# A change to a kernel

A Trainium2 kernel in Tile. Each change is traced through the code before it is run; then its result is given, and at the end why.

## The inputs

From the reference program:

~~~python
D_MODEL = 1024
BATCH = 1
SEQ = 256
DEPTH = 1
CHUNK = 64
Q_BLOCK = 128
MEM_LEN = 256
MEM_HEADS = 4
MEM_DIM = D_MODEL // MEM_HEADS
FOX_DIM = 64
FOX_W = D_MODEL // 4
FOX_HEADS = FOX_W // FOX_DIM
DIFF_QK_DIM = 32
DIFF_V_DIM = 2 * DIFF_QK_DIM
DIFF_W = D_MODEL // 4
DIFF_HEADS = DIFF_W // DIFF_V_DIM
HGRN_DIM = 128
HGRN_W = D_MODEL - FOX_W - DIFF_W
HGRN_HEADS = HGRN_W // HGRN_DIM
MIX_W = FOX_W + DIFF_W + HGRN_W
IN_SIZES = (FOX_W, FOX_W, FOX_W, FOX_HEADS, DIFF_W, DIFF_W, DIFF_W, HGRN_W, HGRN_W, HGRN_W, HGRN_W)
IN_W = sum(IN_SIZES)
N_EXPERTS = 16
N_GROUPS = 4
EXPERTS_PER_GROUP = N_EXPERTS // N_GROUPS
TOP_K = 2
EXPERT_FF = D_MODEL // 2
ALPHA = (2 * DEPTH) ** 0.25
BETA = (8 * DEPTH) ** -0.25
LN_EPS = 1e-5
kernel_name = 'hybrid_fox_diff_hgrn2_moe_encoder'
_drawn_inputs = setup_inputs
def setup_inputs(seed: int = 0) -> dict:
    key = jax.random.key(seed)
    ks = jax.random.split(key, 26)
    f32 = jnp.float32
    def nrm(k, shape, scale):
        return jax.random.normal(k, shape, f32) * scale
    d = D_MODEL
    return {
        'x': nrm(ks[0], (BATCH, SEQ, d), 1.0),
        'mem': nrm(ks[1], (BATCH, MEM_LEN, d), 1.0),
        'ln_in_g': 1.0 + nrm(ks[2], (d,), 0.02),
        'ln_in_b': nrm(ks[3], (d,), 0.02),
        'w_in': nrm(ks[4], (DEPTH, d, IN_W), d ** -0.5),
        'fox_fb': jax.random.uniform(ks[5], (DEPTH, FOX_HEADS), f32, 1.0, 3.0),
        'lam_q1': nrm(ks[6], (DEPTH, DIFF_QK_DIM), 0.1),
        'lam_k1': nrm(ks[7], (DEPTH, DIFF_QK_DIM), 0.1),
        'lam_q2': nrm(ks[8], (DEPTH, DIFF_QK_DIM), 0.1),
        'lam_k2': nrm(ks[9], (DEPTH, DIFF_QK_DIM), 0.1),
        'diff_norm_g': 1.0 + nrm(ks[10], (DEPTH, DIFF_V_DIM), 0.02),
        'hgrn_lb': nrm(ks[11], (DEPTH, HGRN_W), 0.1),
        'hgrn_norm_g': 1.0 + nrm(ks[12], (DEPTH, HGRN_DIM), 0.02),
        'w_out': nrm(ks[13], (DEPTH, MIX_W, d), BETA * MIX_W ** -0.5),
        'mem_wq': nrm(ks[14], (DEPTH, d, d), d ** -0.5),
        'mem_wk': nrm(ks[15], (DEPTH, d, d), d ** -0.5),
        'mem_wv': nrm(ks[16], (DEPTH, d, d), d ** -0.5),
        'mem_wo': nrm(ks[17], (DEPTH, d, d), BETA * d ** -0.5),
        'router_w': nrm(ks[18], (d, N_EXPERTS), d ** -0.5),
        'router_b': nrm(ks[19], (N_EXPERTS,), 0.01),
        'w1': nrm(ks[20], (DEPTH, N_EXPERTS, d, EXPERT_FF), d ** -0.5),
        'w3': nrm(ks[21], (DEPTH, N_EXPERTS, d, EXPERT_FF), d ** -0.5),
        'w2': nrm(ks[22], (DEPTH, N_EXPERTS, EXPERT_FF, d), BETA * EXPERT_FF ** -0.5),
        'ln_g': 1.0 + nrm(ks[23], (DEPTH, 3, d), 0.02),
        'ln_b': nrm(ks[24], (DEPTH, 3, d), 0.02),
    }
def setup_inputs(seed=0):
    import zlib
    import numpy as np
    out = dict(_drawn_inputs(seed))
    spreads = {}
    factors = {'lam_q1': 2.692,
     'lam_k1': 2.687,
     'lam_k2': 8.0,
     'diff_norm_g': 3.487,
     'hgrn_norm_g': 3.507}
    for name, (base, spread) in spreads.items():
        noise = np.random.default_rng([zlib.crc32(name.encode()), seed]).standard_normal(out[name].shape)
        drawn = base * np.exp(spread * noise) if base else spread * noise
        out[name] = jnp.asarray(drawn.astype(out[name].dtype))
    for name, factor in factors.items():
        out[name] = (out[name] * factor).astype(out[name].dtype)
    return out
~~~

## The kernel

This version passes the check below. Parts that the changes do not touch are left out, as marked.

~~~python
import math
from contextlib import ExitStack
import concourse.bass as bass
import concourse.tile as tile
from concourse import mybir
from concourse.masks import make_identity
from concourse._compat import with_exitstack
F32 = mybir.dt.float32
F32R = mybir.dt.float32r
BF = mybir.dt.bfloat16
I32 = mybir.dt.int32
AF = mybir.ActivationFunctionType
OP = mybir.AluOpType
AX = mybir.AxisListType
PSUM = bass.MemoryType.PSUM
P = 128
T = 256
D = 1024
KT = 8
NE = 16
FF = 512
CAP = 64
ALPHA = 2.0 ** 0.25
IALPHA = 1.0 / ALPHA
EPS = 1e-5
LAM_INIT = 0.2
NEG = -1e30
SLOT = 8 * 260
@with_exitstack
def encoder_kernel(
    ctx: ExitStack,
    tc: tile.TileContext,
    x, mem, ln_in_g, ln_in_b, w_in, fox_fb, lam_q1, lam_k1, lam_q2, lam_k2,
# ... lines 34 to 37 left out
):
    nc = tc.nc
    V, S, G, TE = nc.vector, nc.scalar, nc.gpsimd, nc.tensor
    def tap(name, ap):
        if dbg is not None and name in dbg:
            nc.sync.dma_start(dbg[name], ap)
    x, mem, w_in, w_out = x[0], mem[0], w_in[0], w_out[0]
    mem_wq, mem_wk, mem_wv, mem_wo = mem_wq[0], mem_wk[0], mem_wv[0], mem_wo[0]
    w1, w3, w2 = w1[0], w3[0], w2[0]
    out = out[0]
    const = ctx.enter_context(tc.tile_pool(name="const", bufs=1))
    small = ctx.enter_context(tc.tile_pool(name="small", bufs=4))
    keep = ctx.enter_context(tc.tile_pool(name="keep", bufs=1))
    ringa = ctx.enter_context(tc.tile_pool(name="ringa", bufs=1))
    p1 = ctx.enter_context(tc.tile_pool(name="p1", bufs=4, space=PSUM))
    p2 = ctx.enter_context(tc.tile_pool(name="p2", bufs=2, space=PSUM))
    ws = ctx.enter_context(tc.tile_pool(name="ws", bufs=1))
    xa_ctx = ExitStack()
    xa = xa_ctx.enter_context(tc.tile_pool(name="xa", bufs=1))
    mix_ctx = ExitStack()
    mix = mix_ctx.enter_context(tc.tile_pool(name="mix", bufs=1, side="right"))
    NA, NB_, NC_ = 3, 5, 5
    cnt = [0]
    class Ring:
        def __init__(self, slots):
            self.slots, self.pos = slots, 0
        def next(self):
            pool, tag = self.slots[self.pos % len(self.slots)]
            self.pos += 1
            cnt[0] += 1
            return pool.tile([P, SLOT], F32, tag=tag, name=f"w_{cnt[0]}")
    ring = Ring([(ringa, f"wa{i}") for i in range(NA)])
    def t8(dt=F32):
        cnt[0] += 1
        return xa.tile([P, KT, T], dt, tag="t8", name=f"t8_{cnt[0]}", bufs=6)
    def sm(shape, name, dt=F32):
        cnt[0] += 1
        return small.tile(shape, dt, tag=f"sm_{'_'.join(map(str, shape))}_{dt}", name=f"{name}_{cnt[0]}")
    def ps1(name):
        cnt[0] += 1
        return p1.tile([P, 512], F32, tag="p1", name=f"{name}_{cnt[0]}")
    def ps2(name):
        cnt[0] += 1
        return p2.tile([P, 1024], F32, tag="p2", name=f"{name}_{cnt[0]}")
    xz = keep.tile([P, 2, D], F32, tag="xz", name="xz")
    for tb in range(2):
        nc.sync.dma_start(xz[:, tb, :], x[tb * P:(tb + 1) * P, :])
    vecs = const.tile([66, P], F32, tag="vecs", name="vecs")
    S.dma_start(vecs[0:8, :], ln_in_g.rearrange("(a p) -> a p", p=P))
    S.dma_start(vecs[8:16, :], ln_in_b.rearrange("(a p) -> a p", p=P))
    S.dma_start(vecs[16:40, :], ln_g[0].rearrange("l (a p) -> (l a) p", p=P))
    S.dma_start(vecs[40:64, :], ln_b[0].rearrange("l (a p) -> (l a) p", p=P))
    S.dma_start(vecs[64:65, :], hgrn_norm_g)
    S.dma_start(vecs[65:66, 0:64], diff_norm_g)
    S.dma_start(vecs[65:66, 64:128], diff_norm_g)
    def load_w(src, c0, n):
        t = ring.next()
        nc.sync.dma_start(
            t[:, :KT * n].rearrange("p (k n) -> p k n", k=KT),
            src[:, c0:c0 + n].rearrange("(k p) n -> p k n", p=P),
        )
        return t, n
    S.preload_act_table_set("natural_log_exp_and_others")
    ident = const.tile([P, P], F32, tag="ident", name="ident")
    make_identity(nc, ident)
    identb = const.tile([P, P], BF, tag="identb", name="identb")
    make_identity(nc, identb)
    epsc = const.tile([P, 2], F32, tag="epsc", name="epsc")
    G.memset(epsc[:, 0:1], EPS)
    G.memset(epsc[:, 1:2], EPS * IALPHA * IALPHA)
    rowU = mix.tile([P, 2, P], F32, tag="rowU", name="rowU")
    G.memset(rowU, 1.0)
    G.affine_select(out=rowU[:, 0, :], in_=rowU[:, 0, :], compare_op=OP.is_ge, fill=0.0,
                    base=0, pattern=[[1, P]], channel_multiplier=-1)
    rowG = mix.tile([P, 2, P], F32, tag="rowG", name="rowG")
# ... lines 113 to 115 left out
    foxm = mix.tile([P, 2, 2, P], BF, tag="foxm", name="foxm")
# ... lines 117 to 120 left out
    dfm = mix.tile([P, 3, P], BF, tag="dfm", name="dfm")
# ... lines 122 to 124 left out
    LEVELS = [128, 64, 32, 16, 8, 4, 2]
    lmask = {}
    for B in LEVELS:
        h = B // 2
        m = mix.tile([P, P // B, B], BF, tag=f"lm{B}", name=f"lm{B}")
# ... lines 130 to 136 left out
    ones_seg = mix.tile([P, 8, 64], BF, tag="ones_seg", name="ones_seg")
    G.memset(ones_seg, 1.0)
    G.memset(ones_seg[:, :, 0:1], 0.0)
    strict = const.tile([P, 2, P], BF, tag="strict", name="strict")
# ... lines 141 to 143 left out
    iota1 = const.tile([P, CAP], F32, tag="iota1", name="iota1")
    G.iota(iota1, pattern=[[1, CAP]], base=1, channel_multiplier=0,
           allow_small_or_imprecise_dtypes=True)
    tiew = const.tile([P, 4], F32, tag="tiew", name="tiew")
    G.iota(tiew, pattern=[[-1, 4]], base=4, channel_multiplier=0,
           allow_small_or_imprecise_dtypes=True)
    iota16 = const.tile([P, NE], F32, tag="iota16", name="iota16")
    G.iota(iota16, pattern=[[1, NE]], base=0, channel_multiplier=0,
           allow_small_or_imprecise_dtypes=True)
    rw = const.tile([P, KT, 32], F32, tag="rw", name="rw")
    G.memset(rw, 0.0)
    G.dma_start(rw[:, :, 0:NE], router_w.rearrange("(k p) e -> p k e", p=P))
    rb = const.tile([P, NE], F32, tag="rb", name="rb")
    G.dma_start(rb, router_b.unsqueeze(0).to_broadcast([P, NE]))
    fb = const.tile([P, 4], F32, tag="fb", name="fb")
    G.dma_start(fb, fox_fb.to_broadcast([P, 4]))
    lamv = const.tile([P, 4, 32], F32, tag="lamv", name="lamv")
    for i, a in enumerate((lam_q1, lam_k1, lam_q2, lam_k2)):
        G.dma_start(lamv[:, i, :], a.to_broadcast([P, 32]))
    vc = const.tile([P, 66], F32, tag="vc", name="vc")
    vps = ps1("vps")
    TE.transpose(vps[:, :66], vecs, ident[:66, :66])
    V.tensor_copy(vc, vps[:, :66])
    dg8 = const.tile([P, 1], F32, tag="dg8", name="dg8")
    V.tensor_scalar_mul(dg8, vc[:, 65:66], 1.0 - LAM_INIT)
    def gcol(ln, kt):
        return vc[:, kt:kt + 1] if ln < 0 else vc[:, 16 + 8 * ln + kt:17 + 8 * ln + kt]
    def bcol(ln, kt):
        return vc[:, 8 + kt:9 + kt] if ln < 0 else vc[:, 40 + 8 * ln + kt:41 + 8 * ln + kt]
    def bcast_rows(ln, gb):
        for i in range(2):
            src = (ln_in_g, ln_in_b)[i].unsqueeze(0) if ln < 0 else (ln_g, ln_b)[i][0, ln:ln + 1, :]
            row = keep.tile([1, D], F32, tag="row", name=f"row{ln}_{i}")
            G.dma_start(row, src)
            G.partition_broadcast(gb[:, i, :], row)
        return gb
    def rsqrt(dst, v, eps_ap, eps, n):
        l = sm([P, n], "rs_l")
        S.activation(l, v, AF.Ln, bias=eps_ap)
        S.activation(dst, l, AF.Exp, scale=-0.5)
        a = sm([P, n], "rs_a")
        V.scalar_tensor_tensor(a, v, eps, dst, op0=OP.add, op1=OP.mult)
        V.tensor_mul(a, a, dst)
        V.tensor_scalar(a, a, -0.5, 1.5, op0=OP.mult, op1=OP.add)
        V.tensor_mul(dst, dst, a)
    def ln_norm(z, eps_i, eps, chunk=512):
        n = D // chunk
        st = sm([P, n, 6], "st")
        for c in range(n):
            V.bn_stats(st[:, c, :], z[:, c * chunk:(c + 1) * chunk])
        mv = sm([P, 2], "mv")
        V.bn_aggr(mv, st)
        r = sm([P, 1], "rstd")
        rsqrt(r, mv[:, 1:2], epsc[:, eps_i:eps_i + 1], eps, 1)
        V.tensor_scalar(z, z, mv[:, 0:1], r, op0=OP.subtract, op1=OP.mult)
    def do_split(full, a, k0, k1, c0, c1):
        hi, lo = a
        S.copy(hi[:, k0:k1, c0:c1], full)
        V.tensor_sub(lo[:, k0:k1, c0:c1], full, hi[:, k0:k1, c0:c1].bitcast(F32))
    def to_T(src, ln, a, tb, full=None, raw=False):
        c0, c1 = tb * P, (tb + 1) * P
        for half in range(2):
            k0, k1 = half * 4, half * 4 + 4
            ps = ps1("tr")
            for kt in range(k0, k1):
                TE.transpose(ps[:, (kt - k0) * P:(kt - k0 + 1) * P], src[:, kt * P:(kt + 1) * P], ident)
            if full is None:
                cnt[0] += 1
                f = ws.tile([P, 4, P], F32, tag="tf", name=f"tf_{cnt[0]}", bufs=2)
            else:
                f = full[:, k0:k1, c0:c1]
            if raw:
                i = ps.rearrange("p (k t) -> p k t", k=4)
                if half == 0:
                    S.copy(f, i)
                else:
                    V.tensor_copy(f, i)
            else:
                for kt in range(k0, k1):
                    if half == 0:
                        S.activation(f[:, kt - k0, :], ps[:, (kt - k0) * P:(kt - k0 + 1) * P], AF.Identity,
                                     scale=gcol(ln, kt), bias=bcol(ln, kt))
                    else:
                        V.tensor_scalar(f[:, kt - k0, :], ps[:, (kt - k0) * P:(kt - k0 + 1) * P],
                                        gcol(ln, kt), bcol(ln, kt), op0=OP.mult, op1=OP.add)
            if a is not None:
                do_split(f, a, k0, k1, c0, c1)
    def split_w(wt):
        t, n = wt
        cnt[0] += 1
        wh = ws.tile([P, SLOT], F32R, tag="wh", name=f"wh_{cnt[0]}", bufs=2)
        wl = ws.tile([P, SLOT], F32R, tag="wl", name=f"wl_{cnt[0]}", bufs=2)
        for half in range(2):
            sl = slice(half * 4 * n, (half + 1) * 4 * n)
            S.copy(wh[:, sl], t[:, sl])
            V.tensor_sub(wl[:, sl], t[:, sl], wh[:, sl].bitcast(F32))
        return tuple(a[:, :KT * n].rearrange("p (k n) -> p k n", k=KT) for a in (wh, wl))
    def proj_a(o, w, cb, a):
        wh, wl = w
        ah, al = a
        c = slice(cb * P, (cb + 1) * P)
        for kt in range(KT):
            TE.matmul(o, wh[:, kt, c], ah[:, kt, :], start=(kt == 0), stop=False)
            TE.matmul(o, wh[:, kt, c], al[:, kt, :], start=False, stop=False)
        for kt in range(KT):
            TE.matmul(o, wl[:, kt, c], ah[:, kt, :], start=False, stop=(kt == KT - 1))
    def proj_b(o, w, tb, a, order=range(KT)):
        wh, wl = w
        ah, al = a
        c = slice(tb * P, (tb + 1) * P)
        order = list(order)
        for kt in order:
            TE.matmul(o, ah[:, kt, c], wh[:, kt, :], start=(kt == order[0]), stop=False)
            TE.matmul(o, al[:, kt, c], wh[:, kt, :], start=False, stop=False)
        for kt in order:
            TE.matmul(o, ah[:, kt, c], wl[:, kt, :], start=False, stop=(kt == order[-1]))
    LOGEXP, SILU = "natural_log_exp_and_others", "silu_and_others"
    def preload(name):
        tc.keep_in_program_order(S.preload_act_table_set(name))
    def pair():
        return t8(F32R), t8(F32R)
    def act(dt=F32R):
        cnt[0] += 1
        return ws.tile([P, KT, T], dt, tag="act", name=f"act_{cnt[0]}", bufs=2)
    jobs = []
    n_load, n_split = [0], [0]
    def add_job(src, c0, n, fn):
        jobs.append([src, c0, n, fn, None])
    def ahead(loads, splits):
        while n_load[0] < min(loads, len(jobs)):
            j = jobs[n_load[0]]
            j[4] = load_w(*j[:3])
            n_load[0] += 1
        while n_split[0] < min(splits, len(jobs)):
            j = jobs[n_split[0]]
            j[4] = split_w(j[4])
            n_split[0] += 1
    done = [0]
    def run(n=1):
        for _ in range(n):
            i = done[0]
            ahead(i + 4, i + 2)
            jobs[i][3](jobs[i][4])
            done[0] += 1
    def rows2(t):
        return t.rearrange("p k t -> p (k t)").rearrange("p (b c) -> p b c", b=2)
    def job_a(dst, a, evac):
        def fn(w):
            ps = ps1("pa")
            for cb in range(2):
                proj_a(ps[:, cb * T:(cb + 1) * T], w, cb, a)
            evac(dst, ps.rearrange("p (a t) -> p a t", a=2))
        return fn
    def job_b(dst, a, evac):
        def fn(w):
            ps = ps1("pb")
            for tb in range(2):
                proj_b(ps[:, tb * 256:(tb + 1) * 256], w, tb, a)
            evac(dst, ps.rearrange("p (a t) -> p a t", a=2))
        return fn
    def silu(dst, src):
        S.activation(dst, src, AF.Silu)
# ... lines 306 to 310 left out
    hc = mix.tile([P, 4, T], F32, tag="hc", name="hc")
# ... lines 312 to 314 left out
    fq = mix.tile([P, 2, T], F32, tag="fq", name="fq")
    fk = mix.tile([P, 2, T], F32, tag="fk", name="fk")
    fv = mix.tile([P, 2, 256], F32, tag="fv", name="fv")
    dq = mix.tile([P, 2, T], F32, tag="dq", name="dq")
    dk = mix.tile([P, 2, T], F32, tag="dk", name="dk")
    dv = mix.tile([P, 2, 256], F32, tag="dv", name="dv")
    lf = sm([P, 2, 4], "lf")
    def w6(name, dt=F32):
        cnt[0] += 1
        return mix.tile([P, 1536], dt, tag="w6", name=f"{name}_{cnt[0]}", bufs=4)
# ... lines 325 to 346 left out
    def job_fv(w):
        for tb in range(2):
            ps = ps1("fv")
            proj_b(ps[:, :260], w, tb, hT)
            V.tensor_copy(fv[:, tb, :], ps[:, :256])
            V.tensor_add(lf[:, tb, :], ps[:, 256:260], fb)
        fe = sm([P, 2, 4], "fe")
        S.activation(fe, lf, AF.Abs)
        S.activation(fe, fe, AF.Exp, scale=-1.0)
        S.activation(fe, fe, AF.Ln, bias=1.0)
        V.scalar_tensor_tensor(lf, lf, 0.0, fe, op0=OP.min, op1=OP.subtract)
    mv_holder = []
    def job_mv(i):
        def fn(w):
            if not mv_holder:
                mv_holder.append(rows2(t8()))
            job_b(mv_holder[0][:, :, 256 * i:256 * i + 256], memT, V.tensor_copy)(w)
        return fn
    def job_mk(i):
        return job_a(kT[:, 2 * i:2 * i + 2, :], memT, S.copy)
# ... lines 367 to 382 left out
    def res_jobs(wsrc, a, order):
        zp = []
        def half(i, tb, w):
            if not zp:
                zp.extend([ps2("z0"), ps2("z1")])
            c = slice(256 * i, 256 * i + 256)
            proj_b(zp[tb][:, c], w, tb, a, order)
            V.scalar_tensor_tensor(xz[:, tb, c], zp[tb][:, c], IALPHA, h[:, tb, c],
                                   op0=OP.mult, op1=OP.add)
        hold = []
        def job(i):
            def fn(w):
                if i < 2:
                    half(i, 0, w)
                    half(i, 1, w)
                elif i == 2:
                    half(2, 0, w)
                    hold.append(w)
                else:
                    half(3, 0, w)
                    half(2, 1, hold[0])
                    half(3, 1, w)
# ... lines 405 to 409 left out
    yTs, h1T, at, qT = [], [], [], []
# ... lines 411 to 414 left out
    def job_mq(i):
        def fn(w):
            if not qT:
                qT.append(t8())
            job_a(qT[0][:, 2 * i:2 * i + 2, :], h1T, S.copy)(w)
        return fn
# ... lines 421 to 423 left out
    h = keep.tile([P, 2, D], F32, tag="h", name="h")
    mt = rows2(t8())
    for tb in range(2):
        nc.sync.dma_start(mt[:, tb, :], mem[tb * P:(tb + 1) * P, :])
    ahead(2, 0)
    for tb in range(2):
        to_T(mt[:, tb, :], 0, memT, tb, raw=True)
    ahead(3, 1)
    gb = bcast_rows(-1, rows2(t8()))
    for tb in range(2):
# ... lines 434 to 436 left out
    for tb in range(2):
# ... lines 438 to 442 left out
    A = hA[:, :1024].rearrange("p (n t) -> p n t", n=8)
    A01 = hA[:, 1024:1536].rearrange("p (n t) -> p n t", n=4)
    G.memset(hA[:, :1024], 0.0)
    def bc(ap, n):
        return ap.to_broadcast(list(ap.shape[:-1]) + [n])
    def apply_level(Sps, mask):
        V.copy_predicated(A, mask.bitcast(mybir.dt.int16).unsqueeze(1).to_broadcast([P, 8, P]),
                          Sps.rearrange("p (n t) -> p n t", n=8))
    def level_x(B):
        X = w6(f"X{B}")[:, :1024]
# ... lines 453 to 478 left out
    def hgrn_diag():
        sp = ps2("Sd")
        kf, qf = (a.rearrange("p a t -> p (a t)") for a in (hk, hq))
        for n in range(8):
            c = slice(n * P, (n + 1) * P)
            TE.matmul(sp[:, c], kf[:, c], qf[:, c], start=True, stop=True)
        apply_level(sp, identb)
    def hgrn_256():
        X = level_x(256)
        sp1 = ps1("S256")
        for n in range(4):
            TE.matmul(sp1[:, n * P:(n + 1) * P], X[:, n * T:n * T + P], X[:, n * T + P:(n + 1) * T],
                      start=True, stop=True)
        S.copy(A01, sp1.rearrange("p (n t) -> p n t", n=4))
    def hgrn_level(B):
        X = level_x(B)
        sp = ps2(f"S{B}")
        for n in range(8):
            c = slice(n * P, (n + 1) * P)
            TE.matmul(sp[:, c], X[:, c], X[:, c], start=True, stop=True)
        apply_level(sp, lmask[B])
    def hgrn_out(tb):
# ... lines 501 to 519 left out
        for n in range(4):
            TE.transpose(pt[:, n * P:(n + 1) * P], yo[:, n * P:(n + 1) * P], ident)
        V.tensor_scalar(yT[:, 4:8, tb * P:(tb + 1) * P], pt.rearrange("p (n t) -> p n t", n=4),
                        vc[:, 64:65], None, op0=OP.mult)
    def softmax_rows(ps_view, dst_view, nh, scale, name):
        mx = sm([P, nh], name + "mx")
        V.reduce_max(mx, ps_view, axis=AX.X)
        nm = sm([P, nh], name + "nm")
        V.tensor_scalar_mul(nm, mx, -scale)
        se = sm([P, nh], name + "se")
        for i in range(nh):
            S.activation(dst_view[:, i], ps_view[:, i], AF.Exp, scale=scale,
                         bias=nm[:, i:i + 1], accum_out=se[:, i:i + 1])
        r = sm([P, nh], name + "r")
        V.reciprocal(r, se)
        return r
    fox = {}
    def fox_bias():
        L = w6("L").rearrange("p (h a t) -> p h a t", h=4, a=3)
        for hd in range(4):
            G.tensor_scalar(L[:, hd, 0:2, :], rowU, lf[:, 0, hd:hd + 1], None, op0=OP.mult)
            G.tensor_scalar(L[:, hd, 2, :], rowU[:, 0, :], lf[:, 1, hd:hd + 1], None, op0=OP.mult)
        fox["L"] = L
        PT = w6("PT")
        fox["PT0"] = PT[:, :1024].rearrange("p (h t) -> p h t", h=4)
        fox["PT1"] = PT[:, 1024:1536].rearrange("p (h t) -> p h t", h=4)
    def fox_block(tb):
        L, PT0, PT1 = fox["L"], fox["PT0"], fox["PT1"]
        ns = P * (tb + 1)
        psl = ps2("fl")
        tq = slice(tb * P, (tb + 1) * P)
        banks = [psl[:, par * 512:par * 512 + 2 * ns] for par in range(2)]
        for par in range(2):
            bv = banks[par]
            mrhs = foxm[:, :, 1, :] if tb == 0 else foxm.rearrange("p a b t -> p (a b t)")
            TE.matmul(bv if tb else bv.rearrange("p (a t) -> p a t", a=2), identb, mrhs,
                      start=True, stop=False)
        for pr in range(2):
            for par in range(2):
                rows = slice(64 * par, 64 * par + 64)
                TE.matmul(banks[par][:, pr * ns:(pr + 1) * ns], fq[rows, pr, tq], fk[rows, pr, :ns],
                          start=False, stop=False)
# ... lines 562 to 576 left out
        V.reduce_max(mx, psv, axis=AX.X)
# ... lines 578 to 586 left out
        for hh in range(4):
            V.tensor_scalar(pv[:, hh, :], pv[:, hh, :], r[:, hh:hh + 1], None, op0=OP.mult)
        for sb in range(tb + 1):
            pt = ps1("fpt")
            for hh in range(4):
                TE.transpose(pt[:, hh * P:(hh + 1) * P], pv[:, hh, sb * P:(sb + 1) * P], ident)
            ptv = pt.rearrange("p (h t) -> p h t", h=4)
            if sb == 0:
# ... lines 595 to 597 left out
    def fox_out():
        PT0, PT1 = fox["PT0"], fox["PT1"]
        for pr in range(2):
            py = ps1("fy")
            for par in range(2):
                hd, hh = 2 * pr + par, 2 * par + pr
                o = py[64 * par:64 * par + 64, :T]
                TE.matmul(o, fv[:, 0, hd * 64:(hd + 1) * 64], PT0[:, hh, :], start=True, stop=False)
                TE.matmul(o[:, P:T], fv[:, 1, hd * 64:(hd + 1) * 64], PT1[:, hh, :],
                          start=False, stop=True)
            V.tensor_copy(yT[:, pr, :], py[:, :T])
    DSC = 32 ** -0.5
    dst = {}
    def diff_prep():
        lp = sm([P, 2, 32], "lp")
        V.tensor_mul(lp[:, 0, :], lamv[:, 0, :], lamv[:, 1, :])
        V.tensor_mul(lp[:, 1, :], lamv[:, 2, :], lamv[:, 3, :])
        ls = sm([P, 2], "ls")
        V.reduce_sum(ls, lp, axis=AX.X)
        S.activation(ls, ls, AF.Exp)
        lam = sm([P, 1], "lam")
        V.scalar_tensor_tensor(lam, ls[:, 0:1], LAM_INIT, ls[:, 1:2], op0=OP.add, op1=OP.subtract)
        dst["lam"] = lam
    def diff_head(hd):
        lam = dst["lam"]
        j, hj = hd // 2, hd % 2
        psl = ps2("dl")
        for m in range(2):
            TE.matmul(psl[:, m * 512:m * 512 + 384], identb, dfm.rearrange("p a t -> p (a t)"),
                      start=True, stop=False)
        for m in range(2):
            i = 2 * hj + m
            rows = slice(32 * i, 32 * i + 32)
            bv = psl[:, m * 512:m * 512 + 384]
            TE.matmul(bv[:, 0:128], dq[rows, j, 0:128], dk[rows, j, 0:128],
                      start=False, stop=False, tile_position=(32 * i, 0))
            TE.matmul(bv[:, 128:384], dq[rows, j, 128:256], dk[rows, j, :],
                      start=False, stop=True, tile_position=(32 * i, 0))
        e = w6("de")[:, :768].rearrange("p (m c) -> p m c", m=2)
        psv = psl.rearrange("p (m c) -> p m c", m=2)
        rr = []
        for tb in range(2):
            c = slice(0, 128) if tb == 0 else slice(128, 384)
            rr.append(softmax_rows(psv[:, :, c], e[:, :, c], 2, DSC, f"d{tb}"))
        for tb in range(2):
            c = slice(0, 128) if tb == 0 else slice(128, 384)
            r2 = sm([P, 1], "r2")
            V.tensor_mul(r2, rr[tb][:, 1:2], lam)
            V.tensor_scalar(e[:, 1, c], e[:, 1, c], r2, None, op0=OP.mult)
            V.scalar_tensor_tensor(e[:, 0, c], e[:, 0, c], rr[tb][:, 0:1], e[:, 1, c],
                                   op0=OP.mult, op1=OP.subtract)
        dT = w6("dT")[:, :384]
        pt = ps1("dpt")
        for q, c0 in enumerate((0, 128, 256)):
            TE.transpose(pt[:, q * P:(q + 1) * P], e[:, 0, c0:c0 + P], ident)
        S.copy(dT, pt[:, :384])
        dyp = ps1("dy")
        rows = slice(64 * hj, 64 * hj + 64)
        o = dyp[rows, :T]
        TE.matmul(o, dv[:, 0, hd * 64:(hd + 1) * 64], dT[:, 0:256], start=True, stop=False)
        TE.matmul(o[:, P:T], dv[:, 1, hd * 64:(hd + 1) * 64], dT[:, 256:384],
                  start=False, stop=True)
        if hj == 0:
            dst[j] = w6("dy")
        S.copy(dst[j][rows, :T], o)
    def diff_norm(j):
        sq = dst[j]
        y, s2 = sq[:, :T], sq[:, 1024:1024 + T]
        V.tensor_mul(s2, y, y)
        pm = ps1("dms")
        TE.matmul(pm[:, :T], blk1, s2, start=True, stop=True)
        ms, rs, a = sq[:, 256:512], sq[:, 512:768], sq[:, 768:1024]
        V.tensor_scalar_add(ms, pm[:, :T], EPS)
# ... lines 671 to 673 left out
        V.tensor_mul(a, a, rs)
        V.tensor_scalar(a, a, -0.5, 1.5, op0=OP.mult, op1=OP.add)
        V.tensor_mul(rs, rs, a)
        V.scalar_tensor_tensor(yT[:, 2 + j, :], y, dg8, rs, op0=OP.mult, op1=OP.mult)
    blk1 = mix.tile([P, P], F32, tag="blk1", name="blk1")
    G.memset(blk1, 0.0)
    for i in range(2):
        G.memset(blk1[64 * i:64 * i + 64, 64 * i:64 * i + 64], 1.0 / 64)
    def split_y(k0):
        if not yTs:
            yTs.extend((act(), act()))
        do_split(yT[:, k0:k0 + 2, :], yTs, k0, k0 + 2, 0, T)
    hgrn_256()
# ... lines 687 to 715 left out
    split_y(0)
    run()
    diff_head(2)
    diff_norm(0)
    run()
    diff_head(3)
    run()
    diff_norm(1)
    split_y(2)
    tap("yT", yT)
    mix_ctx.close()
    rb_pool = ctx.enter_context(tc.tile_pool(name="ringb", bufs=1, side="right"))
    ering = Ring([(rb_pool, f"wb{i}") for i in range(NB_)])
    def load_chunk(e, i):
        t = ering.next()[:, :2048]
        if i < 4:
            tv = t.rearrange("p (k n) -> p k n", k=4)
            nc.sync.dma_start(tv, (w1, w3)[i // 2][e, 512 * (i % 2):512 * (i % 2) + 512, :].rearrange(
                "(k p) n -> p k n", p=P))
        else:
            tv = t.rearrange("p (k n) -> p k n", k=2)
            nc.sync.dma_start(tv, w2[e, 256 * (i - 4):256 * (i - 4) + 256, :].rearrange(
                "(k p) n -> p k n", p=P))
        return tv
    echunks = []
    for pr in range(NE // 2):
        echunks += [(2 * pr + ee, i) for ee in range(2) for i in range(4)]
        echunks += [(2 * pr + ee, 4 + i) for i in range(2) for ee in range(2)]
    n_chunk = [0]
    experts = [[[None] * 6 for _ in range(2)] for _ in range(NE // 2)]
    def expert_chunks(n):
        for _ in range(min(n, len(echunks) - n_chunk[0])):
            e, i = echunks[n_chunk[0]]
            experts[e // 2][e % 2][i] = load_chunk(e, i)
            n_chunk[0] += 1
    def expert_ahead(pr):
        expert_chunks(12 * (pr + 1) - n_chunk[0])
    EPSA = EPS * IALPHA * IALPHA
    def residual(ln, t):
        gb = bcast_rows(ln, rows2(t))
        for tb in range(2):
            G.tensor_mul(h[:, tb, :], xz[:, tb, :], gb[:, 0, :])
            G.tensor_add(h[:, tb, :], h[:, tb, :], gb[:, 1, :])
    run(4)
    h1T.extend((act(), act()))
    for tb in range(2):
        ln_norm(xz[:, tb, :], 1, EPSA)
# ... lines 763 to 770 left out
    PmT = t8().rearrange("p k t -> p (k t)").rearrange("p (b s h t) -> p b s h t", b=2, s=2, h=4)
    at.extend((act(), act()))
    for tb in range(2):
        tq = slice(tb * P, (tb + 1) * P)
        psl = ps2("ml")
        for hd in range(4):
            for kk in range(2):
# ... lines 778 to 781 left out
        for hd in range(4):
            V.tensor_scalar(pv[:, hd, :], pv[:, hd, :], r[:, hd:hd + 1], None, op0=OP.mult)
        for sb in range(2):
            pt = ps1("mpt")
            for hd in range(4):
                TE.transpose(pt[:, hd * P:(hd + 1) * P], pv[:, hd, sb * P:(sb + 1) * P], ident)
            if sb == 0:
                S.copy(PmT[:, tb, sb], pt.rearrange("p (h t) -> p h t", h=4))
            else:
                V.tensor_copy(PmT[:, tb, sb], pt.rearrange("p (h t) -> p h t", h=4))
        for g in range(2):
            pa = ps1("ma")
            for dd in range(4):
                d = 4 * g + dd
                for sb in range(2):
                    TE.matmul(pa[:, dd * P:(dd + 1) * P], mv[:, sb, d * P:(d + 1) * P],
                              PmT[:, tb, sb, d // 2, :], start=(sb == 0), stop=(sb == 1))
            cnt[0] += 1
            f = ws.tile([P, 4, P], F32, tag="tf", name=f"tf_{cnt[0]}", bufs=2)
            if g == 0:
                S.copy(f, pa.rearrange("p (k t) -> p k t", k=4))
            else:
                V.tensor_copy(f, pa.rearrange("p (k t) -> p k t", k=4))
            do_split(f, at, 4 * g, 4 * g + 4, tb * P, (tb + 1) * P)
    xa_ctx.close()
    rc_pool = ctx.enter_context(tc.tile_pool(name="ringc", bufs=1, reuse_waits="tile"))
    ering.slots += [(rc_pool, f"wc{i}") for i in range(NC_)]
    ahead(len(jobs), 0)
    expert_chunks(NC_)
    run(4)
    ering.slots += ring.slots
    expert_chunks(NA)
    n2 = xz
    h2T = act(F32)
    biased = sm([P, 2, NE], "biased")
    scores = sm([P, 2, NE], "scores")
    lg = ps1("lg")
    for tb in range(2):
        ln_norm(xz[:, tb, :], 1, EPSA)
        to_T(xz[:, tb, :], 1, None, tb, full=h2T)
        rp = ps1("rp")
        for g in range(4):
            for k2 in range(2):
                kt = 2 * g + k2
                TE.matmul(rp[32 * g:32 * g + 32, :P], rw[:, kt, :], h2T[:, kt, tb * P:(tb + 1) * P],
                          start=(k2 == 0), stop=(k2 == 1), tile_position=(0, 32 * g))
        rs = ws.tile([P, 4, P], F32, tag="tf", name=f"rs_{tb}", bufs=2)[:, 0, :]
        V.tensor_copy(rs, rp[:, :P])
        TE.transpose(lg[:, tb * P:(tb + 1) * P], rs, ident)
        z = sm([P, NE], "z")
        V.reduce_sum(z, lg[:, tb * P:(tb + 1) * P].rearrange("p (g e) -> p e g", g=4)[:, :NE, :],
# ... lines 833 to 836 left out
        V.tensor_add(biased[:, tb, :], scores[:, tb, :], rb)
    residual(1, act(F32))
    tap("h2", h)
    tap("scores", scores)
# ... lines 841 to 850 left out
    V.tensor_tensor(t1, t1, t2, op=OP.max)
# ... lines 852 to 854 left out
    V.reduce_max(gm, gs, axis=AX.X)
    V.tensor_tensor(t1, gs, bc(gm.unsqueeze(2), 4), op=OP.is_ge)
    V.tensor_mul(t1, t1, tiew.unsqueeze(1).to_broadcast([P, 2, 4]))
    V.reduce_max(gm, t1, axis=AX.X)
    V.tensor_tensor(t2, t1, bc(gm.unsqueeze(2), 4), op=OP.is_equal)
    ing = sm([P, 2, 4], "ing")
    V.tensor_scalar(ing, t2, -NEG, NEG, op0=OP.mult, op1=OP.add)
    msk = sm([P, 2, NE], "msk")
    mskg = msk.rearrange("p b (g e) -> p b g e", g=4)
    V.tensor_tensor(mskg, bg, bc(t2.unsqueeze(3), 4), op=OP.mult)
    V.tensor_tensor(mskg, mskg, bc(ing.unsqueeze(3), 4), op=OP.add)
    sel = sm([P, 2, NE], "sel")
    gate = const.tile([P, 2, NE], F32, tag="gate", name="gate")
    oh = sm([P, 2, NE], "oh")
    for tb in range(2):
# ... lines 870 to 876 left out
        V.scalar_tensor_tensor(sel[:, tb, :], iota16, f8[:, 1:2], sel[:, tb, :],
                               op0=OP.is_equal, op1=OP.add)
    V.tensor_mul(oh, sel, scores)
    gsum = sm([P, 2], "gsum")
    V.reduce_sum(gsum, oh, axis=AX.X)
    V.reciprocal(gsum, gsum)
    V.tensor_tensor(gate, oh, bc(gsum.unsqueeze(2), NE), op=OP.mult)
    selb = sm([P, 2, NE], "selb", BF)
    V.tensor_copy(selb, sel)
    tap("gate", gate)
    pp = ps1("pos")
    TE.matmul(pp[:, 0:NE], strict[:, 0, :], selb[:, 0, :], start=True, stop=True)
    TE.matmul(pp[:, NE:2 * NE], strict[:, 1, :], selb[:, 0, :], start=True, stop=False)
    TE.matmul(pp[:, NE:2 * NE], strict[:, 0, :], selb[:, 1, :], start=False, stop=True)
    TE.matmul(pp[:, 2 * NE:3 * NE], strict[:, 1, :], selb[:, 0, :], start=True, stop=False)
    TE.matmul(pp[:, 2 * NE:3 * NE], strict[:, 1, :], selb[:, 1, :], start=False, stop=True)
    pos = const.tile([P, 2, NE], F32, tag="pos", name="pos")
    V.scalar_tensor_tensor(pos, pp[:, :2 * NE].rearrange("p (b e) -> p b e", b=2), 1.0, sel,
                           op0=OP.add, op1=OP.mult)
    cmax = sm([P, 1], "cmax")
    V.reduce_max(cmax, pp[:, 2 * NE:3 * NE], axis=AX.X)
    cmaxi = const.tile([P, 1], I32, tag="cmaxi", name="cmaxi")
    V.tensor_copy(cmaxi, cmax)
    preload(SILU)
    def mt_tile(shape, tag, name):
        cnt[0] += 1
        return ws.tile(shape, F32, tag=tag, name=f"{name}_{cnt[0]}", bufs=2)
    def gather(pr):
        pk = mt_tile([P, 7, 256], "act", "pk")
        poh, pgd = (pk[:, i].rearrange("p (b e c) -> p b e c", b=2, e=2) for i in range(2))
        es = slice(2 * pr, 2 * pr + 2)
        V.tensor_tensor(poh, iota1.unsqueeze(1).unsqueeze(1).to_broadcast([P, 2, 2, CAP]),
                        bc(pos[:, :, es].unsqueeze(3), CAP), op=OP.is_equal)
        G.tensor_tensor(pgd, poh, bc(gate[:, :, es].unsqueeze(3), CAP), op=OP.mult)
        xgT = mt_tile([P, KT, P], "wh", "xgT")
        for half in range(2):
            xg = ps1("xg")
            for k in range(4):
                kt = 4 * half + k
                o = xg[:, k * P:(k + 1) * P]
                for tb in range(2):
                    TE.matmul(o, n2[:, tb, kt * P:(kt + 1) * P],
                              poh[:, tb].rearrange("p e c -> p (e c)"), start=(tb == 0), stop=(tb == 1))
            for k in range(4):
                kt = 4 * half + k
                if half == 0:
                    S.activation(xgT[:, kt, :], xg[:, k * P:(k + 1) * P], AF.Identity,
                                 scale=gcol(1, kt), bias=bcol(1, kt))
                else:
                    V.tensor_scalar(xgT[:, kt, :], xg[:, k * P:(k + 1) * P],
                                    gcol(1, kt), bcol(1, kt), op0=OP.mult, op1=OP.add)
        gt_ps = ps1("gt")
        for tb in range(2):
            TE.transpose(gt_ps[:, tb * P:(tb + 1) * P],
                         pgd[:, tb].rearrange("p e c -> p (e c)"), ident)
        pgT = pk[:, 2].rearrange("p (b t) -> p b t", b=2)
        V.tensor_copy(pgT, gt_ps[:, :2 * P].rearrange("p (b t) -> p b t", b=2))
        return xgT, pgT, pk
    def stage1(xgT, pk, ee, we):
        hp = []
        for wi in range(2):
            hps = ps1(f"h{wi}")
            for kt in range(KT):
                for half in range(2):
                    TE.matmul(hps[64 * half:64 * half + 64, :256], xgT[:, kt, ee * CAP:(ee + 1) * CAP],
                              we[2 * wi + kt // 4][:, kt % 4, half * 256:half * 256 + 256],
                              start=(kt == 0), stop=(kt == KT - 1))
            hp.append(hps)
        hid = pk[:, 3 + 2 * ee]
        S.activation(hid, hp[0][:, :256], AF.Silu)
        V.tensor_mul(hid, hid, hp[1][:, :256])
        hps = ps1("hidT")
        for c in range(2):
            TE.transpose(hps[:, c * P:(c + 1) * P], hid[:, c * P:(c + 1) * P], ident)
        hidT = pk[:, 4 + 2 * ee].rearrange("p (c f s) -> p c f s", c=2, f=2)
        S.copy(hidT, hps[:, :2 * P].rearrange("p (c f s) -> p c f s", c=2, f=2))
        return hidT
    def stage2(hidTs, wss, pgT):
        yp = [ps1("y"), ps1("y")]
        for kt in range(4):
            for half in range(2):
                c = slice(half * 512, half * 512 + 512)
                for ee in range(2):
                    TE.matmul(yp[half][64 * ee:64 * ee + 64, :], hidTs[ee][:, kt % 2, kt // 2, :],
                              wss[ee][4 + kt // 2][:, kt % 2, c], start=(kt == 0), stop=(kt == 3))
        ysb = mt_tile([P, D], "wl", "ysb")
        S.copy(ysb[:, :512], yp[0])
        V.tensor_copy(ysb[:, 512:], yp[1])
        for tb in range(2):
            cp = ps2("cp")
            for half in range(2):
                c = slice(half * 512, half * 512 + 512)
                TE.matmul(cp[:, c], pgT[:, tb, :], ysb[:, c], start=True, stop=True)
            V.scalar_tensor_tensor(h[:, tb, :], cp, IALPHA, h[:, tb, :], op0=OP.mult, op1=OP.add)
    g = gather(0)
    for pr in range(NE // 2):
        expert_ahead(pr + 1)
        wss = experts[pr]
        hidTs = [stage1(g[0], g[2], ee, wss[ee]) for ee in range(2)]
        pgT = g[1]
        if pr + 1 < NE // 2:
            g = gather(pr + 1)
        stage2(hidTs, wss, pgT)
    gslot = ering.slots[ering.pos % len(ering.slots)]
    gb = ering.next()[:, :2 * D].rearrange("p (a d) -> p a d", a=2)
    ering.slots.remove(gslot)
    ering.pos = 0
    bcast_rows(2, gb)
    rv = nc.values_load(cmaxi[0:1, 0:1], min_val=0, max_val=T)
    with tc.If(rv > CAP):
        hxs = [mt_tile([P, KT, P], "wh", "xgT") for _ in range(2)]
        for tb in range(2):
            ps = ps2("otr")
            for kt in range(KT):
                TE.transpose(ps[:, kt * P:(kt + 1) * P], n2[:, tb, kt * P:(kt + 1) * P], ident)
            for kt in range(KT):
                V.tensor_scalar(hxs[tb][:, kt, :], ps[:, kt * P:(kt + 1) * P],
                                gcol(1, kt), bcol(1, kt), op0=OP.mult, op1=OP.add)
        go = sm([P, 2, NE], "go")
        V.tensor_scalar(go, pos, float(CAP), None, op0=OP.is_gt)
        V.tensor_mul(go, go, gate)
        V.tensor_scalar_mul(go, go, IALPHA)
        for e in range(NE):
            we = [load_chunk(e, i) for i in range(6)]
            for tb in range(2):
                hp = []
                for wi in range(2):
                    hps = ps1(f"oh{wi}")
                    for kt in range(KT):
                        TE.matmul(hps, hxs[tb][:, kt, :], we[2 * wi + kt // 4][:, kt % 4, :],
                                  start=(kt == 0), stop=(kt == KT - 1))
                    hp.append(hps)
                hid = mt_tile([P, D], "wl", "ysb")
                S.activation(hid[:, :FF], hp[0], AF.Silu)
                V.tensor_mul(hid[:, :FF], hid[:, :FF], hp[1])
                tp = ps1("ohT")
                for c in range(4):
                    TE.transpose(tp[:, c * P:(c + 1) * P], hid[:, c * P:(c + 1) * P], ident)
                hT4 = hid[:, FF:]
                V.tensor_copy(hT4, tp)
                yp = ps2("oy")
                for half in range(2):
                    for kt in range(4):
                        TE.matmul(yp[:, half * 512:half * 512 + 512], hT4[:, kt * P:(kt + 1) * P],
                                  we[4 + kt // 2][:, kt % 2, half * 512:half * 512 + 512],
                                  start=(kt == 0), stop=(kt == 3))
                V.scalar_tensor_tensor(h[:, tb, :], yp, go[:, tb, e:e + 1], h[:, tb, :],
                                       op0=OP.mult, op1=OP.add)
    preload(LOGEXP)
    for tb in range(2):
        z = h[:, tb, :]
        ln_norm(z, 1, EPSA)
        V.tensor_mul(z, z, gb[:, 0, :])
        V.tensor_add(z, z, gb[:, 1, :])
        nc.sync.dma_start(out[tb * P:(tb + 1) * P, :], z)
_INS = ['x', 'mem', 'ln_in_g', 'ln_in_b', 'w_in', 'fox_fb', 'lam_q1', 'lam_k1', 'lam_q2', 'lam_k2',
        'diff_norm_g', 'hgrn_norm_g', 'w_out', 'mem_wq', 'mem_wk', 'mem_wv', 'mem_wo',
        'router_w', 'router_b', 'w1', 'w3', 'w2', 'ln_g', 'ln_b']
_OUTS = [((1, 256, 1024), 'float32')]
def kernel(**inputs):
# ... lines 1037 to 1043 left out
    for name in _INS:
        a = _np.ascontiguousarray(inputs[name])
        arrays[f"in_{name}_dram"] = a
        args.append(nc.dram_tensor(f"in_{name}_dram", a.shape, _mybir.dt.from_np(a.dtype), kind="ExternalInput").ap())
    for i, (shape, dtype) in enumerate(_OUTS):
        dt = _mybir.dt.from_np(_np.dtype(dtype))
        args.append(nc.dram_tensor(f"out_{i}_dram", shape, dt, kind="ExternalOutput").ap())
    with _tile.TileContext(nc) as tc:
        encoder_kernel(tc, *args)
    r = _run(nc, [arrays], core_ids=[0])
    got = tuple(r.results[0][f"out_{i}_dram"] for i in range(len(_OUTS)))
    return got[0]
~~~

## The check

Each version is built for the chip and then run in the instruction-level simulator with its race detector on. The run must end, and the outputs must be finite and agree with the reference within bounds. A version can fail by a data race, a semaphore race, a deadlock, NaN or inf, wrong values, a read of memory that it has not written, or a refusal by the build. The simulator fills memory that was never written with NaN and refuses most reads of bytes that still belong to an earlier tile. Tile gives a tile its slot at its first write; tiles of one tag take their slots in the order in which the code first writes them, while other ready work may be reordered; a deadlock over slots is found when the kernel is built.

## Change 1, to the kernel above

~~~diff
--- before.py
+++ after.py
@@ -49,24 +49,26 @@
     small = ctx.enter_context(tc.tile_pool(name="small", bufs=4))
     keep = ctx.enter_context(tc.tile_pool(name="keep", bufs=1))
     ringa = ctx.enter_context(tc.tile_pool(name="ringa", bufs=1))
-    p1 = ctx.enter_context(tc.tile_pool(name="p1", bufs=4, space=PSUM))
-    p2 = ctx.enter_context(tc.tile_pool(name="p2", bufs=2, space=PSUM))
+    ps_ctx = ExitStack()
+    p1 = ps_ctx.enter_context(tc.tile_pool(name="p1", bufs=4, space=PSUM))
+    p2 = ps_ctx.enter_context(tc.tile_pool(name="p2", bufs=2, space=PSUM))
+    pools = [p1]
     ws = ctx.enter_context(tc.tile_pool(name="ws", bufs=1))
     xa_ctx = ExitStack()
     xa = xa_ctx.enter_context(tc.tile_pool(name="xa", bufs=1))
     mix_ctx = ExitStack()
     mix = mix_ctx.enter_context(tc.tile_pool(name="mix", bufs=1, side="right"))
-    NA, NB_, NC_ = 3, 5, 5
+    NA, NB_, NC_ = 3, 5, 6
     cnt = [0]
     class Ring:
         def __init__(self, slots):
             self.slots, self.pos = slots, 0
-        def next(self):
-            pool, tag = self.slots[self.pos % len(self.slots)]
+        def next(self, n=SLOT):
+            pool, tag, bufs = self.slots[self.pos % len(self.slots)]
             self.pos += 1
             cnt[0] += 1
-            return pool.tile([P, SLOT], F32, tag=tag, name=f"w_{cnt[0]}")
-    ring = Ring([(ringa, f"wa{i}") for i in range(NA)])
+            return pool.tile([P, n], F32, tag=tag, name=f"w_{cnt[0]}", bufs=bufs)
+    ring = Ring([(ringa, f"wa{i}", 1) for i in range(NA)])
     def t8(dt=F32):
         cnt[0] += 1
         return xa.tile([P, KT, T], dt, tag="t8", name=f"t8_{cnt[0]}", bufs=6)
@@ -75,7 +77,7 @@
         return small.tile(shape, dt, tag=f"sm_{'_'.join(map(str, shape))}_{dt}", name=f"{name}_{cnt[0]}")
     def ps1(name):
         cnt[0] += 1
-        return p1.tile([P, 512], F32, tag="p1", name=f"{name}_{cnt[0]}")
+        return pools[0].tile([P, 512], F32, tag="p1", name=f"{name}_{cnt[0]}")
     def ps2(name):
         cnt[0] += 1
         return p2.tile([P, 1024], F32, tag="p2", name=f"{name}_{cnt[0]}")
@@ -725,9 +727,9 @@
     tap("yT", yT)
     mix_ctx.close()
     rb_pool = ctx.enter_context(tc.tile_pool(name="ringb", bufs=1, side="right"))
-    ering = Ring([(rb_pool, f"wb{i}") for i in range(NB_)])
+    ering = Ring([(rb_pool, f"wb{i}", 1) for i in range(NB_)])
     def load_chunk(e, i):
-        t = ering.next()[:, :2048]
+        t = ering.next(2048)
         if i < 4:
             tv = t.rearrange("p (k n) -> p k n", k=4)
             nc.sync.dma_start(tv, (w1, w3)[i // 2][e, 512 * (i % 2):512 * (i % 2) + 512, :].rearrange(
@@ -805,12 +807,12 @@
             do_split(f, at, 4 * g, 4 * g + 4, tb * P, (tb + 1) * P)
     xa_ctx.close()
     rc_pool = ctx.enter_context(tc.tile_pool(name="ringc", bufs=1, reuse_waits="tile"))
-    ering.slots += [(rc_pool, f"wc{i}") for i in range(NC_)]
+    ering.slots += [(rc_pool, f"wc{i}", 1) for i in range(NC_)]
     ahead(len(jobs), 0)
     expert_chunks(NC_)
     run(4)
-    ering.slots += ring.slots
-    expert_chunks(NA)
+    ering.slots += ring.slots + [(ws, "wl", 2)] * 2
+    expert_chunks(NA + 2)
     n2 = xz
     h2T = act(F32)
     biased = sm([P, 2, NE], "biased")
@@ -897,6 +899,8 @@
     V.reduce_max(cmax, pp[:, 2 * NE:3 * NE], axis=AX.X)
     cmaxi = const.tile([P, 1], I32, tag="cmaxi", name="cmaxi")
     V.tensor_copy(cmaxi, cmax)
+    ps_ctx.close()
+    pools[0] = ctx.enter_context(tc.tile_pool(name="p8", bufs=8, space=PSUM, reuse_waits="tile"))
     preload(SILU)
     def mt_tile(shape, tag, name):
         cnt[0] += 1
@@ -908,7 +912,8 @@
         V.tensor_tensor(poh, iota1.unsqueeze(1).unsqueeze(1).to_broadcast([P, 2, 2, CAP]),
                         bc(pos[:, :, es].unsqueeze(3), CAP), op=OP.is_equal)
         G.tensor_tensor(pgd, poh, bc(gate[:, :, es].unsqueeze(3), CAP), op=OP.mult)
-        xgT = mt_tile([P, KT, P], "wh", "xgT")
+        xy = mt_tile([P, 2, D], "wh", "xy")
+        xgT = xy[:, 0, :].rearrange("p (k t) -> p k t", k=KT)
         for half in range(2):
             xg = ps1("xg")
             for k in range(4):
@@ -931,7 +936,7 @@
                          pgd[:, tb].rearrange("p e c -> p (e c)"), ident)
         pgT = pk[:, 2].rearrange("p (b t) -> p b t", b=2)
         V.tensor_copy(pgT, gt_ps[:, :2 * P].rearrange("p (b t) -> p b t", b=2))
-        return xgT, pgT, pk
+        return xgT, pgT, pk, xy[:, 1, :]
     def stage1(xgT, pk, ee, we):
         hp = []
         for wi in range(2):
@@ -951,7 +956,7 @@
         hidT = pk[:, 4 + 2 * ee].rearrange("p (c f s) -> p c f s", c=2, f=2)
         S.copy(hidT, hps[:, :2 * P].rearrange("p (c f s) -> p c f s", c=2, f=2))
         return hidT
-    def stage2(hidTs, wss, pgT):
+    def stage2(hidTs, wss, pgT, ysb):
         yp = [ps1("y"), ps1("y")]
         for kt in range(4):
             for half in range(2):
@@ -959,38 +964,34 @@
                 for ee in range(2):
                     TE.matmul(yp[half][64 * ee:64 * ee + 64, :], hidTs[ee][:, kt % 2, kt // 2, :],
                               wss[ee][4 + kt // 2][:, kt % 2, c], start=(kt == 0), stop=(kt == 3))
-        ysb = mt_tile([P, D], "wl", "ysb")
         S.copy(ysb[:, :512], yp[0])
         V.tensor_copy(ysb[:, 512:], yp[1])
         for tb in range(2):
-            cp = ps2("cp")
             for half in range(2):
                 c = slice(half * 512, half * 512 + 512)
-                TE.matmul(cp[:, c], pgT[:, tb, :], ysb[:, c], start=True, stop=True)
-            V.scalar_tensor_tensor(h[:, tb, :], cp, IALPHA, h[:, tb, :], op0=OP.mult, op1=OP.add)
+                cp = ps1("cp")
+                TE.matmul(cp, pgT[:, tb, :], ysb[:, c], start=True, stop=True)
+                V.scalar_tensor_tensor(h[:, tb, c], cp, IALPHA, h[:, tb, c], op0=OP.mult, op1=OP.add)
     g = gather(0)
     for pr in range(NE // 2):
         expert_ahead(pr + 1)
         wss = experts[pr]
         hidTs = [stage1(g[0], g[2], ee, wss[ee]) for ee in range(2)]
-        pgT = g[1]
+        pgT, ysb = g[1], g[3]
         if pr + 1 < NE // 2:
             g = gather(pr + 1)
-        stage2(hidTs, wss, pgT)
-    gslot = ering.slots[ering.pos % len(ering.slots)]
-    gb = ering.next()[:, :2 * D].rearrange("p (a d) -> p a d", a=2)
-    ering.slots.remove(gslot)
-    ering.pos = 0
+        stage2(hidTs, wss, pgT, ysb)
+    gb = ering.next(2 * D).rearrange("p (a d) -> p a d", a=2)
+    ering.slots = ring.slots
     bcast_rows(2, gb)
     rv = nc.values_load(cmaxi[0:1, 0:1], min_val=0, max_val=T)
     with tc.If(rv > CAP):
-        hxs = [mt_tile([P, KT, P], "wh", "xgT") for _ in range(2)]
+        hxs = [mt_tile([P, KT, P], "wh", "hx") for _ in range(2)]
         for tb in range(2):
-            ps = ps2("otr")
             for kt in range(KT):
-                TE.transpose(ps[:, kt * P:(kt + 1) * P], n2[:, tb, kt * P:(kt + 1) * P], ident)
-            for kt in range(KT):
-                V.tensor_scalar(hxs[tb][:, kt, :], ps[:, kt * P:(kt + 1) * P],
+                ps = ps1("otr")
+                TE.transpose(ps[:, :P], n2[:, tb, kt * P:(kt + 1) * P], ident)
+                V.tensor_scalar(hxs[tb][:, kt, :], ps[:, :P],
                                 gcol(1, kt), bcol(1, kt), op0=OP.mult, op1=OP.add)
         go = sm([P, 2, NE], "go")
         V.tensor_scalar(go, pos, float(CAP), None, op0=OP.is_gt)
@@ -1006,7 +1007,7 @@
                         TE.matmul(hps, hxs[tb][:, kt, :], we[2 * wi + kt // 4][:, kt % 4, :],
                                   start=(kt == 0), stop=(kt == KT - 1))
                     hp.append(hps)
-                hid = mt_tile([P, D], "wl", "ysb")
+                hid = mt_tile([P, D], "act", "hid")
                 S.activation(hid[:, :FF], hp[0], AF.Silu)
                 V.tensor_mul(hid[:, :FF], hid[:, :FF], hp[1])
                 tp = ps1("ohT")
@@ -1014,14 +1015,14 @@
                     TE.transpose(tp[:, c * P:(c + 1) * P], hid[:, c * P:(c + 1) * P], ident)
                 hT4 = hid[:, FF:]
                 V.tensor_copy(hT4, tp)
-                yp = ps2("oy")
                 for half in range(2):
+                    c = slice(half * 512, half * 512 + 512)
+                    yp = ps1("oy")
                     for kt in range(4):
-                        TE.matmul(yp[:, half * 512:half * 512 + 512], hT4[:, kt * P:(kt + 1) * P],
-                                  we[4 + kt // 2][:, kt % 2, half * 512:half * 512 + 512],
+                        TE.matmul(yp, hT4[:, kt * P:(kt + 1) * P], we[4 + kt // 2][:, kt % 2, c],
                                   start=(kt == 0), stop=(kt == 3))
-                V.scalar_tensor_tensor(h[:, tb, :], yp, go[:, tb, e:e + 1], h[:, tb, :],
-                                       op0=OP.mult, op1=OP.add)
+                    V.scalar_tensor_tensor(h[:, tb, c], yp, go[:, tb, e:e + 1], h[:, tb, c],
+                                           op0=OP.mult, op1=OP.add)
     preload(LOGEXP)
     for tb in range(2):
         z = h[:, tb, :]
~~~

### Trace

1. The hunks in order.
- Pools: `p1`, `p2` move into `ps_ctx`; `NC_` 5 to 6; ring slots become (pool, tag, bufs); `next(n)` takes a width.
- `ps1` draws from `pools[0]`.
- `ering` slots `wb0..4` get bufs 1; `load_chunk` asks for [P, 2048].
- `wc0..5`; the ring then gains `wa0..2` and two entries of (`ws`, "wl", 2); `expert_chunks(NA + 2)`.
- After `cmaxi`, `ps_ctx.close()` and a new PSUM pool `p8`, bufs 8.
- `gather`: `xy` [P, 2, D] under tag "wh" holds `xgT` and `ysb`.
- `stage2`: `ysb` passed in; `cp` becomes one `ps1` per half.
- After the loop: `gb` from the ring, then `ering.slots = ring.slots`.
- `If` body: `ps2` uses become `ps1`; `hid` moves to tag "act".

2. PSUM swap. `p1` is 4 × 2 KiB and `p2` is 2 × 4 KiB per partition, 8 banks together. `p8` is 8 × [P, 512] fp32, again 8 banks. The Trainium skill, "PSUM — Partial Sum Buffer", gives 8 banks of 2 KiB per partition, so `p8` fits only after `ps_ctx.close()`, which precedes it. Is a closed-pool tile read later? The last, `pp`, is read by the `pos` and `cmax` lines, both above the close. Every printed `ps2` call below the close ("cp", "otr", "oy") is removed. `ps_ctx.close()` runs while `ws`, opened later, is still open; `ws` is SBUF, and the Trainium skill does not say whether that order matters.

3. SBUF. Old `ringc`: 5 × 8320 = 41600 bytes per partition. New: 6 × 8192 = 49152, up 7552. `ringb` drops from 41600 to 40960. `ringc` opens after `xa_ctx.close()`, and `xa` held 6 × 8192 = 49152, exactly the new size. `xy` is 8192 bytes against 8320 for "wh"; `hid` is 4096 against 8192 for "act". Neither tag grows.

4. Expert ring in the main loop. Calls between the creation of `ering` and line 806 are left out, so the starting `pos` is not known. The slots go from 13 to 5 + 6 + 3 + 2 = 16. The first "wl" chunks wait for `split_w` tiles to be released by the last `run(4)`, which is written above `expert_chunks(NA + 2)`. If `pos` stands at 5 when `wc` is added, `expert_chunks(6)` uses indices 5..10 of 11, and the next five use 11..15 of 16: `wa0..2`, "wl", "wl". Chunk c then sits in slot c mod 16 and waits for chunk c − 16. For "wl" with two bufs, chunk 30 follows 14 and chunk 31 follows 15, the same distance.
- pr = 0: `expert_ahead(1)` loads up to chunk 23. Chunks 16..23 wait for 0..7, read by `stage1` of pair 0, whose chunks 0..11 are already placed.
- pr = 3: chunks 48..59 wait for 32..43; 32..35 go in `stage2` of pair 2, 36..43 in `stage1` of pair 3.
- pr = 7: nothing is left to load.
No chunk waits on its own reader. `ysb` has left "wl", so the tag has no competing user here.

5. `xy` and `ysb`. `xy[:, 0, :]` is written fully by the eight evacuations of `gather` before `stage1` reads it. `xy[:, 1, :]` is written by `S.copy(ysb[:, :512], yp[0])` and `V.tensor_copy(ysb[:, 512:], yp[1])` before the `cp` matmuls. `pgT, ysb = g[1], g[3]` is taken before `g` is rebound. Tag "wh" has two bufs: `xy` of pr and pr + 1 are live together, and `xy` of pr + 2 is first written in trip pr + 1, after `stage2(pr)` has finished with its tile. Two suffice.

6. New `cp`. Each is a [P, 512] fp32 output, one bank, `start=True, stop=True`. The vector instruction reads one PSUM input, `cp`, and updates `h[:, tb, c]`; the halves cover 0..512 and 512..1024. `stage2` holds two `yp` plus `cp` tiles in eight bufs, with no shortage.

7. `gb`. With `pos` equal to the chunk count, 96 chunks give `pos` = 96, 96 mod 16 = 0, so `gb` takes `wb0`, width 2048, and `pos` becomes 97. It is outside `wa0..2`, so the `If` loads do not queue behind `gb`. Under another starting `pos` it could land in a `wa` slot, where the `If` loads would wait on the final `ln_norm` readers, which only adds a blockage.

8. The ring inside `tc.If(rv > CAP)`. `ering.slots = ring.slots` leaves three entries, (`ringa`, `wa0..2`, bufs 1). The body runs `we = [load_chunk(e, i) for i in range(6)]`. For e = 0 from `pos` = 97:
- we[0] → `wa1`, we[1] → `wa2`, we[2] → `wa0`
- we[3] → `wa1`, we[4] → `wa2`, we[5] → `wa0`
For any starting `pos`, we[i + 3] shares the one-slot tag of we[i]. The old code kept 12 slots here.

9. Can we[0] be released before we[3] is needed? The readers are `we[2 * wi + kt // 4]` inside `for tb in range(2)`. For tb = 0, wi = 0 reads we[0], we[1], wi = 1 reads we[2] (kt 0..3) and we[3] (kt 4..7), and `yp` reads we[4], we[5]. For tb = 1 all six are read again. The load of we[3] needs all readers of we[0] done, including the tb = 1, wi = 0 matmuls into the tb = 1 `oh0` tile. Could those be hoisted? Tiles of one tag are first written in code order. Under tag "p1" the order is tb = 0: `oh0`, `oh1`, `ohT`, `oy`, `oy`; then tb = 1: `oh0`. So `oh0` of tb = 1 follows `ohT` of tb = 0. That transpose reads `hid`, which needs `V.tensor_mul(hid[:, :FF], hid[:, :FF], hp[1])`, which needs `oh1` finished, which needs we[3]. The cycle: we[3] load → release of we[0] → `oh0` (tb = 1) → `ohT` (tb = 0) → `oh1` kt 4..7 → we[3] load. A second cycle runs through `oy` (tb = 0), which needs we[4], which waits on we[1], read again at tb = 1. Eight PSUM bufs do not break either, since the constraint is write order, not space.

10. Does the branch have to be taken? The body is traced and scheduled whatever `rv` turns out to be, and a deadlock over slots is found when the kernel is built. The counts per expert do not enter.

11. The rest of the body. `hxs` takes both "wh" bufs after the last `xy` is released. Each "otr" tile is written and read at `[:, :P]` only. `hid` under "act" follows the last `pk`; `h2T` is not read below the router lines that are printed. The split `oy` keeps `start=(kt == 0)` per bank with matching columns `c`. All sound.

12. Weighing. Step 9 gives a slot cycle from printed lines, on every schedule and for every starting `pos`, at expert 0 of the `If` body. A build refusal over pool closing order (step 2) or space (step 3) is possible but not shown. The forecast is a deadlock over the `wa` slots, found at build.

Verdict before the run: it deadlocks (chance of passing: 4 in 100).

### Result

The version deadlocked.

~~~text
DeadlockException: Deadlock detected!
Tile w_609_4706 (needed by I-4707, InstDMACopy from kernel.py::735) is waiting for a slot of tag 'wa1' of pool 'ringa' (bufs=1); all of that tag's slots are held by w_606_4700.
Tile w_610_4708 (needed by I-4709, InstDMACopy from kernel.py::739) is waiting for a slot of tag 'wa2' of pool 'ringa' (bufs=1); all of that tag's slots are held by w_607_4702.
Tile w_611_4710 (needed by I-4711, InstDMACopy from kernel.py::739) is waiting for a slot of tag 'wa0' of pool 'ringa' (bufs=1); all of that tag's slots are held by w_608_4704.
If the tiles on a line above must be live at the same time, raise bufs= for their tag or give some of them another tag.
  line 1052, in kernel: with _tile.TileContext(nc) as tc:
~~~

## Trying a fix

Steps 8 and 9 found this fault: `w_609`, `w_610` and `w_611` are we[3..5], waiting for `wa1`, `wa2`, `wa0`, held by we[0..2], `w_606` to `w_608`. `ering.slots = ring.slots` sets it off. Six live chunks need six slots; dropping only `gb`'s entry supplies them.

~~~diff
--- before.py
+++ after.py
@@ -982,6 +982,8 @@
             g = gather(pr + 1)
         stage2(hidTs, wss, pgT, ysb)
+    gslot = ering.slots[ering.pos % len(ering.slots)]
     gb = ering.next(2 * D).rearrange("p (a d) -> p a d", a=2)
-    ering.slots = ring.slots
+    ering.slots.remove(gslot)
+    ering.pos = 0
     bcast_rows(2, gb)
     rv = nc.values_load(cmaxi[0:1, 0:1], min_val=0, max_val=T)
~~~

Fifteen entries remain after `gb`'s is removed, so a chunk in the `If` waits for the chunk fifteen calls earlier, which belongs to an earlier expert or to the finished main loop. `hid` uses "act", so both "wl" buffers serve chunks. No tag grows. The remaining risk is a fault behind the deadlock: a space refusal, the order in which `ps_ctx` closes, or a race at the bank reuse by `p8`. The named waits concern only the ring, which favours a pass. Chance of passing: 87 in 100.

The patched version passed the check.

The run confirms that the kernel builds, runs and agrees with the reference; the patched version was not run on a chip. The patch cures the fault: it adds slots and no order. It gives up only the change's narrowing of the ring to `wa0..2`. Whichever entry `gb` takes, fifteen entries and fifteen buffers are left. That "both "wl" buffers serve chunks" rests on `gb` not landing in "wl"; `pos` 96 would put it in `wb0`, which left-out calls leave unproven.

## Why change 1 failed

The deciding rule is the check's: tiles of one tag are first written in code order, so the tb = 1 `oh0` cannot overtake the tb = 0 `ohT`, although "p1" has eight bufs. The earlier kernel had the same six loads and reads; after `ering.slots.remove(gslot)` it kept 12 one-slot tags, so six consecutive chunks never shared one.

On a chip. The build stops while the instructions are being ordered, so no program exists and nothing reaches a chip.

The trace in hindsight. Step 9 decided it, on the three-tag count of step 8; both hold. Steps 4 and 7 rested on left-out lines: step 4 assumed `pos` = 5 when `wc` is added, and step 7 assumed `pos` equal to the chunk count. The first load in the `If` sits on `wa1`, which agrees with `pos` = 97 modulo 3 and tests no more than that. The patched version keeps the early `ps_ctx.close()`, `p8` and the larger `ringc`, so the doubts of steps 2 and 3 are settled as harmless to the build. The second cycle of step 9, through `oy` and we[4], is removed by the same repair. The readers of `gb` that step 7 has in mind are the `V.tensor_mul` and `V.tensor_add` lines after `ln_norm`, which does not read `gb` itself. The blockage raised there is excluded by `ering.slots.remove(gslot)`.

To carry over. When a change shrinks the slot list of a ring, count the tiles drawn from it that must be live together, here six chunks read in both `tb` trips, against the distinct slots left, including in an `If` body that may never be taken.
